# A change to a kernel

A Trainium2 kernel in raw Bass. Each change is traced through the code before it is run; then its result is given, and at the end why.

## The inputs

From the reference program:

~~~python
D_MODEL = 1024
BATCH = 1
SEQ = 1024
DEPTH = 1
DEC_BATCH = 8
DEC_SEQ = 1
PAST_LEN = 1024
PAGE_SIZE = 128
NSA_HEADS = 8
NSA_KV = 2
NSA_GROUP = NSA_HEADS // NSA_KV
NSA_DH = 64
BRANCH_WIDTH = 512
CMP_STRIDE = 16
CMP_BLOCK = 2 * CMP_STRIDE
CMP_HID = 128
SEL_BLOCK = 64
N_SELECT = 16
WINDOW = 512
Q_BLOCK = 128
N_KV_STREAMS = 6
N_CACHE_STREAMS = 4
N_BUCKETS = 32
MAX_DISTANCE = 128
DN_HEADS = 4
DN_DK = 128
DN_DV = 128
DN_CONV = 4
DN_CHUNK = 64
DN_CONV_DIM = DN_HEADS * (2 * DN_DK + DN_DV)
HG_HEADS = 4
HG_DK = 128
HG_DV = 128
HG_CHUNK = 64
N_EXPERTS = 16
N_EXPERT_GROUPS = 4
EXPERTS_PER_GROUP = N_EXPERTS // N_EXPERT_GROUPS
TOP_K = 2
D_EXPERT = 512
MOE_ROW_BLOCK = 128
D_PLE = 256
DEEPNORM_ALPHA = (2 * DEPTH) ** 0.25
DEEPNORM_BETA = (8 * DEPTH) ** -0.25
EPS = 1e-6
NEG = -1e30
D_IN = sum(IN_SPLITS)
kernel_name = 'nsa_deltanet_hgrn2_moe_decoder_step'
~~~

The reference program's inputs, by name, type and shape:

~~~text
x_prompt: float32 [1, 1024, 1024]
x_sample: float32 [8, 1, 1024]
cache_nsa: float32 [1, 80, 128, 4, 2, 64]
state_win: float32 [1, 8, 512, 2, 2, 64]
state_dn_conv: float32 [1, 8, 3, 1536]
state_dn: float32 [1, 8, 4, 128, 128]
state_hg: float32 [1, 8, 4, 128, 128]
page_table: int32 [8, 8]
p_prompt: float32 [1, 1, 1024, 256]
p_sample: float32 [1, 8, 1, 256]
w_in: float32 [1, 1024, 8480]
w_cmp1: float32 [1, 2, 2048, 128]
w_cmp2: float32 [1, 2, 128, 64]
pe_cmp: float32 [1, 2, 32, 64]
dn_conv_w: float32 [1, 4, 1536]
dn_a_log: float32 [1, 4]
dn_dt_bias: float32 [1, 4]
dn_norm_w: float32 [1, 128]
hg_lb_logits: float32 [1, 512]
hg_norm_w: float32 [1, 128]
w_branch: float32 [1, 3, 512, 1024]
w_out: float32 [1, 1024, 1024]
ln1_g: float32 [1, 1024]
ln1_b: float32 [1, 1024]
ln2_g: float32 [1, 1024]
ln2_b: float32 [1, 1024]
w_router: float32 [1024, 16]
router_bias: float32 [16]
w_exp_gate: float32 [1, 16, 1024, 512]
w_exp_up: float32 [1, 16, 1024, 512]
w_exp_down: float32 [1, 16, 512, 1024]
w_ple: float32 [1, 256, 1024]
w_ple_gate: float32 [1, 1024, 1024]
rel_bias: float32 [32, 8]
~~~

## The kernel

This version passes the check below. Parts that the changes do not touch are left out, as marked.

~~~python
from contextlib import ExitStack
import concourse.bass as bass
import numpy as np
# ... lines 4 to 9 stand in the diff
P = 128
D = 1024
KT = D // P
TP = 1024
NB = 8
T = TP + NB
NW = 3
W = T // NW
BLK = 128
NBLK = TP // BLK
DH = 64
GR = 4
G = 2
NH = G * GR
PAST = 1024
# ... lines 25 to 27 left out
STR = 16
NCMP = TP // STR - 1
SELB = 64
NSB = 17
NBUCK = 32
LSEL = 1280
LWIN = 768
NEG = -1e30
# ... lines 36 to 41 stand in the diff
NTT = NBLK + 1
def mid(ap, n):
    return ap.unsqueeze(1).to_broadcast([ap.shape[0], n, ap.shape[1]])
def last(ap, n):
    return ap.unsqueeze(2).to_broadcast([ap.shape[0], ap.shape[1], n])
class Link:
    def __init__(self, eng, sem):
        self.eng, self.sem, self.n = eng, sem, 0
    def __call__(self, ins):
        self.n += 1
        ins.then_inc(self.sem, 1)
        self.eng.wait_ge(self.sem, self.n)
class Semaphores(dict):
    def __init__(self, core, stage):
        self.core, self.stage = core, stage
    def __missing__(self, name):
        self[name] = self.core.sem(f"{self.stage}_{name}")
        return self[name]
class Core:
    def __init__(self, nc, dram):
        self.nc = nc
        self.dram = dram
        self.ps = nc.alloc_psum_tensor("ps", [P, 8, 512], F32)
        self.held = []
    def sem(self, name):
        self.held.append(self.nc.alloc_semaphore(name))
        return self.held[-1]
    def retire(self):
        self.nc.all_engine_barrier()
# ... lines 71 to 76 stand in the diff
    z_ready = c.sem(f"{name}_z_ready")
    z_copied = c.sem(f"{name}_z_copied")
    assert ntiles % 2 == 0
    with nc.sbuf_tensor(f"{name}_w", [P, 2, KT, P], F32) as wb, nc.Block() as block:
        @block.sync
        def _(sp):
            with sp.Fori(0, ntiles // 2) as i:
                for j in range(2):
                    sp.wait_ge(z_ready, 2 * i + j + 1)
                    sp.dma_start(wb[:, j], wt[2 * i + j]).then_inc(w_here[j], 16)
        @block.tensor
        def _(pe):
            pe.sem_inc(z_ready, 2)
            with pe.Fori(0, ntiles // 2) as i:
                for j in range(2):
                    pe.wait_ge(w_here[j], 16 * i + 16)
# ... lines 93 to 99 left out
        def _(act):
            act.sem_inc(z_copied, 2)
            with act.Fori(0, ntiles // 2) as i:
                for j in range(2):
                    act.wait_ge(z_ready, 2 * i + j + 3)
                    act.activation(dst[:, 2 * i + j, :].rearrange("p (n w) -> p n w", n=NW),
                                   ps[:, 3 * j:3 * j + NW, 0:W], ACT.Copy).then_inc(z_copied, 1)
def load_shared(c):
    nc, dr = c.nc, c.dram
    loaded = c.sem("shared_loaded")
    with nc.Block() as block:
        @block.sync
        def _(sp):
            sp.dma_start(c.xT[:], dr["xT"]).then_inc(loaded, 16)
            sp.dma_start(c.ident[:], dr["ident"]).then_inc(loaded, 16)
            sp.wait_ge(loaded, 32)
        @block.vector
        def _(dve):
            dve.memset(c.ones[:], 1.0)
            dve.memset(c.eps[:], EPS)
def small_projection(c, name, dst):
    nc, ps, xT = c.nc, c.ps, c.xT
    w_here, z_ready = c.sem(f"{name}_w_here"), c.sem(f"{name}_z_ready")
    with nc.sbuf_tensor(f"{name}_w", [P, KT, 96], F32) as wb, nc.Block() as block:
        @block.sync
        def _(sp):
            sp.dma_start(wb[:], c.dram["w_small"]).then_inc(w_here, 16)
        @block.tensor
        def _(pe):
            pe.wait_ge(w_here, 16)
            for n in range(NW):
                for k in range(KT):
                    mm = pe.matmul(ps[0:96, n, 0:W], wb[:, k, :], xT[:, k, n * W:(n + 1) * W],
                                   start=(k == 0), stop=(k == KT - 1))
            mm.then_inc(z_ready, 1)
        @block.scalar
        def _(act):
            act.wait_ge(z_ready, 1)
            act.activation(dst[:].rearrange("p (n w) -> p n w", n=NW), ps[0:96, 0:NW, 0:W], ACT.Copy)
def nsa_prepare(c, q, kv, small):
    nc, ps, dr = c.nc, c.ps, c.dram
    s = Semaphores(c, "prep")
    with ExitStack() as ctx:
        rb = ctx.enter_context(nc.sbuf_tensor("prep_rb", [33, NH], F32))
        hot = ctx.enter_context(nc.sbuf_tensor("prep_hot", [33, LSEL + LWIN], F32))
        bv = ctx.enter_context(nc.sbuf_tensor("prep_bv", [NH, LSEL + LWIN], F32))
        block = ctx.enter_context(nc.Block())
# ... lines 147 to 167 left out
        def _(act):
            act.activation(small[0:24, :], small[0:24, :], ACT.Sigmoid).then_inc(s["gate"], 1)
        @block.vector
        def _(dve):
            dve.tensor_scalar(q, q, DH ** -0.5, None, ALU.mult)
            dve.wait_ge(s["gt"], 1)
            dve.tensor_copy(c.gtok[:], ps[:, 4, 0:256].rearrange("p (i h) -> p i h", h=32)[:, :, 0:24])
            dve.wait_ge(s["bias"], 1)
            dve.tensor_copy(bv[:].rearrange("p (n w) -> p n w", n=4), ps[0:NH, 0:4, :]).then_inc(s["biasc"], 1)
def nsa_samples_scores(c, q, kv, Ss, kc, vc):
    nc, ps, dr = c.nc, c.ps, c.dram
    s = Semaphores(c, "ns")
    HB = NB // 2
    with ExitStack() as ctx:
        sb = lambda n, sh, dt=F32: ctx.enter_context(nc.sbuf_tensor(f"ns_{n}", sh, dt))
# ... lines 183 to 192 left out
        block = ctx.enter_context(nc.Block())
# ... lines 194 to 213 left out
        def _(pe):
# ... lines 215 to 219 left out
            def compress(st, g, src, nseq, dst_bank):
                r = slice(g * DH, (g + 1) * DH)
                for t in range(32):
                    lo = t // STR
# ... lines 224 to 328 left out
        sb = lambda n, sh, dt=F32: ctx.enter_context(nc.sbuf_tensor(f"nw_{n}", sh, dt))
# ... lines 330 to 332 left out
        block = ctx.enter_context(nc.Block())
        @block.sync
        def _(sp):
            for b in range(NB):
                if b >= 2:
                    sp.wait_ge(s2["turned"], b - 1)
                sp.dma_start(wk[:, b % 2], dr["state_win"][b].rearrange("(n p) f -> p n f", p=P)[:, :, 0:P]).then_inc(s2[f"in{b % 2}"], 16)
# ... lines 340 to 381 left out
SO_END = SO_CMP + NCMP + 1
def nsa_samples_finish(c, kv, Ss, vc):
    nc, ps, dr = c.nc, c.ps, c.dram
    s = Semaphores(c, "nf")
    BR = ((0, SO_WIN), (SO_WIN, SO_CMP), (SO_CMP, SO_CMP + NCMP))
    with ExitStack() as ctx:
        sb = lambda n, sh, dt=F32: ctx.enter_context(nc.sbuf_tensor(f"nf_{n}", sh, dt))
# ... lines 389 to 394 left out
        own = sb("own", [64, NB])
        gs = sb("gs", [64, 3])
        imap = sb("imap", [NCMP, NSB])
        grp = sb("grp", [64, 64])
        idx = sb("idx", [64, NSB])
# ... lines 400 to 403 left out
        eq = sb("eq", [64, NSB])
        dm = sb("dm", [64, 16])
        pt = sb("pt", [P, 15, 64])
        block = ctx.enter_context(nc.Block())
# ... lines 408 to 424 left out
        def _(dve):
# ... lines 426 to 450 left out
            sel = Ss[:, 0:PAST].rearrange("p (n k) -> p n k", k=SELB)
# ... lines 452 to 513 left out
def nsa_prompt(c, q, kv, kc, vc):
    nc, ps, dr = c.nc, c.ps, c.dram
# ... lines 516 to 518 left out
    with ExitStack() as ctx:
        sb = lambda n, sh, dt=F32: ctx.enter_context(nc.sbuf_tensor(f"np_{n}", sh, dt))
# ... lines 521 to 526 left out
        block = ctx.enter_context(nc.Block())
# ... lines 528 to 530 left out
        def blocks(i):
            ws, ww, wc = widths(i)
            out = [(n * P, P, 0, n) for n in range(i + 1)]
            out += [(ws + n * P, P, 1, max(0, i - 4) + n) for n in range(ww // P)]
            return out + [(ws + ww, wc, 2, 0)]
# ... lines 536 to 549 left out
        def _(pe):
# ... lines 551 to 571 left out
            cnt = [0, 0]
            def turn(n, grp):
# ... lines 574 to 607 left out
        def _(dve):
# ... lines 609 to 611 left out
            turned = np.cumsum([0] + [len(groups(i)) for _, i, _ in steps]).tolist()
# ... lines 613 to 698 left out
def inverse_norm(c, name, x, ntiles, mean, post):
    nc, ps = c.nc, c.ps
    s = Semaphores(c, name)
    with nc.sbuf_tensor(f"{name}_sq", [P, 2, T], F32) as sq, nc.sbuf_tensor(f"{name}_r", [P, 2, T], F32) as rr, nc.Block() as block:
        @block.gpsimd
        def _(pool):
            for m in range(ntiles):
                if m >= 2:
                    pool.wait_ge(s["ss"], m - 1)
                pool.tensor_tensor(sq[:, m % 2], x[:, m], x[:, m], ALU.mult).then_inc(s["sq"], 1)
# ... lines 709 to 728 left out
        def _(dve):
            for m in range(ntiles):
                dve.wait_ge(s["r"], m + 1)
                post(dve, m, rr[:, m % 2]).then_inc(s["done"], 1)
# ... lines 733 to 738 left out
            def _(sp):
                sp.dma_start(w[:], w_in).then_inc(s["in"], 16)
                sp.wait_ge(s["in"], 16)
            @block.scalar
            def _(act):
                for m in range(H4):
                    act.activation(gate[:, m], gate[:, m], ACT.Silu)
# ... lines 746 to 749 left out
            def _(dve):
                for m in range(2):
                    dve.tensor_tensor(o[:, m], o[:, m], gate[:, m], ALU.mult)
            @block.gpsimd
            def _(pool):
                for m in range(2, 4):
                    pool.tensor_tensor(o[:, m], o[:, m], gate[:, m], ALU.mult)
def deltanet_conv(c, z):
    nc, dr = c.nc, c.dram
    NT = 12
    s = Semaphores(c, "cv")
    with ExitStack() as ctx:
        sb = lambda n, sh: ctx.enter_context(nc.sbuf_tensor(f"cv_{n}", sh, F32))
# ... lines 763 to 765 left out
        st = sb("st", [P, NT, 3 + 3 * NB])
        block = ctx.enter_context(nc.Block())
        @block.sync
        def _(sp):
            sp.dma_start(cw[:], dr["conv_w"]).then_inc(s["in"], 16)
            sp.dma_start(hist[:], dr["conv_state"]).then_inc(s["in"], 16)
            sp.wait_ge(s["st"], 2)
            sp.dma_start(dr["o_conv"], st[:]).then_inc(s["out"], 16)
            sp.wait_ge(s["out"], 16)
        @block.gpsimd
        def _(pool):
            pool.wait_ge(s["in"], 32)
            pool.tensor_copy(st[:, :, 0:3], z[:, 0:NT, TP - 3:TP])
            sv = st[:, :, 3:3 + 3 * NB].rearrange("p m (b t) -> p m b t", t=3)
            pool.tensor_copy(sv[:, :, :, 0:2], hist[:, :, :, 1:3]).then_inc(s["st"], 1)
            pool.tensor_copy(sv[:, :, :, 2], z[:, 0:NT, TP:T]).then_inc(s["st"], 1)
        @block.vector
        def _(dve):
# ... lines 784 to 786 left out
            for m in range(NT):
                if m >= 2:
                    dve.wait_ge(s["silu"], m - 1)
                yy = y[:, m % 2]
# ... lines 791 to 799 left out
        def _(act):
            for m in range(NT):
                act.wait_ge(s["y"], m + 1)
                act.activation(z[:, m], y[:, m % 2], ACT.Silu).then_inc(s["silu"], 1)
def deltanet_scalars(c, small, reset, gcol, bcol, egcol, sel):
    nc, ps, dr = c.nc, c.ps, c.dram
    s = Semaphores(c, "ds")
    with ExitStack() as ctx:
        sb = lambda n, sh: ctx.enter_context(nc.sbuf_tensor(f"ds_{n}", sh, F32))
# ... lines 809 to 811 left out
        block = ctx.enter_context(nc.Block())
        a, A = slice(32, 36), small[32:36, :]
        @block.sync
        def _(sp):
            sp.dma_start(par[a], dr["dn_par"]).then_inc(s["in"], 16)
# ... lines 817 to 852 left out
        def _(pe):
            pe.wait_ge(s["g"], 1)
            pe.wait_ge(s["b"], 1)
            for k, r in enumerate((slice(32, 36), slice(64, 68))):
                for i in range(NBLK):
                    t = pe.transpose(ps[:, k, 4 * i:4 * i + 4], small[r, i * BLK:(i + 1) * BLK], c.ident[r, r])
            t.then_inc(s["t"], 1)
def deltanet_prompt(c, z, small, gcol, bcol, egcol, sel, S, o):
    nc, ps, dr = c.nc, c.ps, c.dram
    s = Semaphores(c, "dp")
    C = H4 * P
    with ExitStack() as ctx:
        sb = lambda n, sh: ctx.enter_context(nc.sbuf_tensor(f"dp_{n}", sh, F32))
        up = sb("up", [P, LEV, P])
        lo = sb("lo", [P, 3, P])
        egb, kt, vt, dec, A, AT, at, X, Y, Wm, vn, qg, kd, rhs, qks = (sb(n, [P, C]) for n in (
# ... lines 869 to 871 left out
        block = ctx.enter_context(nc.Block())
# ... lines 873 to 876 left out
        def _(sp):
            sp.dma_start(up[:], dr["up"]).then_inc(s["in"], 16)
            sp.dma_start(lo[:], dr["lo"]).then_inc(s["in"], 16)
# ... lines 880 to 1002 left out
def store_states(c, name, S, out):
    nc = c.nc
    sem = c.sem(f"{name}_stored")
    with nc.Block() as block:
        @block.sync
        def _(sp):
            sp.dma_start(out, S).then_inc(sem, 16)
            sp.wait_ge(sem, 16)
def recurrent_samples(c, name, state_in, state_out, o, q, k, vT, decay, beta=None):
    nc, ps, dr = c.nc, c.ps, c.dram
# ... lines 1013 to 1016 left out
        sb = lambda n, sh: ctx.enter_context(nc.sbuf_tensor(f"{name}_{n}", sh, F32))
# ... lines 1018 to 1022 left out
        block = ctx.enter_context(nc.Block())
        @block.sync
        def _(sp):
            sp.dma_start(S[:], state_in).then_inc(s["in"], 16)
            sp.wait_ge(s["u"], NPR // N)
            sp.dma_start(state_out, S[:]).then_inc(s["out"], 16)
            sp.wait_ge(s["out"], 16)
# ... lines 1030 to 1070 left out
    nc, ps = c.nc, c.ps
# ... lines 1072 to 1074 left out
        def _(pe):
            for k, r in enumerate(rows):
                for h in range(H4):
                    mm = pe.matmul(ps[:, k, h * NB:(h + 1) * NB], sel[r:r + 4, h, :], small[r:r + 4, TP:T], start=True, stop=True)
            mm.then_inc(mmd, 1)
        @block.vector
        def _(dve):
            dve.wait_ge(mmd, 1)
            dve.tensor_copy(dst[:].rearrange("p k h b -> p k (h b)"), ps[:, 0:len(rows), 0:H4 * NB])
def deltanet(c, small):
    nc, dr = c.nc, c.dram
    o = c.oT[1]
    with ExitStack() as ctx:
        sb = lambda n, sh: ctx.enter_context(nc.sbuf_tensor(f"dn_{n}", sh, F32))
        z = sb("z", [P, 16, T])
        gcol, bcol, egcol = sb("gcol", [P, NBLK, H4]), sb("bcol", [P, NBLK, H4]), sb("egcol", [P, NBLK, H4])
        sel = sb("sel", [P, H4, P])
# ... lines 1092 to 1104 left out
def hgrn2(c):
    nc, ps, dr = c.nc, c.ps, c.dram
    o = c.oT[2]
    with ExitStack() as ctx:
        sb = lambda n, sh: ctx.enter_context(nc.sbuf_tensor(f"hg_{n}", sh, F32))
# ... lines 1110 to 1114 left out
        with ExitStack() as c2:
            s2 = lambda n, sh: c2.enter_context(nc.sbuf_tensor(f"hg_{n}", sh, F32))
            up = s2("up", [P, LEV, P])
# ... lines 1118 to 1122 left out
            at = s2("at", [P, NBLK, P])
# ... lines 1124 to 1131 left out
            def _(sp):
                sp.dma_start(up[:], dr["up"]).then_inc(s["in"], 16)
                sp.wait_ge(s["Su"], H4 * NBLK)
                sp.dma_start(dr["o_hg_p"], S[:]).then_inc(s["out"], 16)
                sp.wait_ge(s["out"], 16)
# ... lines 1137 to 1167 left out
            def _(dve):
# ... lines 1169 to 1175 left out
                for h in range(H4):
                    q, k = z[:, h, 0:TP], z[:, 4 + h, 0:TP]
                    G = Gs[:, h % 2]
# ... lines 1179 to 1196 left out
                            dve.tensor_tensor(v(E[:])[:, :, 0], anchor, Gv[:, :, 0], ALU.subtract).then_inc(s["D"], 1)
# ... lines 1198 to 1222 left out
                    dve.tensor_copy(kt[:].rearrange("p (a b) t -> p a (b t)", a=2), ps[:, 6:8, :]).then_inc(s["at"], 1)
# ... lines 1224 to 1273 left out
def merge(c, mT):
    nc, ps, dr = c.nc, c.ps, c.dram
# ... lines 1276 to 1278 left out
    with ExitStack() as ctx:
        sb = lambda n, sh: ctx.enter_context(nc.sbuf_tensor(f"mg_{n}", sh, F32))
        wg = sb("wg", [P, 3, KT, P])
# ... lines 1282 to 1284 left out
        block = ctx.enter_context(nc.Block())
        win = lambda t: t.rearrange("p (n w) -> p n w", n=NW)
        @block.sync
        def _(sp):
            with sp.Fori(0, KT) as m:
                for b in range(3):
                    sp.wait_ge(s["wfree"], 3 * m + b + 1)
                    sp.dma_start(wg[:, b], dr["w_mg"][3 * m + b]).then_inc(wg_here[b], 16)
                    sp.dma_start(wb[:, b], dr["w_br"][3 * m + b]).then_inc(wb_here[b], 16)
# ... lines 1294 to 1321 left out
        def _(dve):
            dve.sem_inc(s["br_read"], 1)
            dve.sem_inc(s["sg_used"], 1)
            with dve.Fori(0, KT) as m:
                for b in range(3):
# ... lines 1327 to 1334 left out
                    if b:
                        dve.tensor_tensor(mT[:, m, :], mT[:, m, :], tmp[:], ALU.add).then_inc(s["link"], 1)
                        dve.wait_ge(s["link"], 2 * m + b)
def rows(t):
    return BLK if t < NBLK else NB
def norm_rows(dve, act_sems, link, y, r, st, gb, n):
    asked, given = act_sems
# ... lines 1342 to 1345 left out
    dve.engine_nop().then_inc(asked, 1)
    dve.wait_ge(given, n + 1)
# ... lines 1348 to 1350 left out
def inverse_root(act, eps, st, r, asked, given, own, n):
    act.wait_ge(asked, n + 1)
    act.activation(st[0:r, 14:15], st[0:r, 13:14], ACT.Ln, bias=eps[0:r]).then_inc(own, 1)
    act.wait_ge(own, n + 1)
    act.activation(st[0:r, 14:15], st[0:r, 14:15], ACT.Exp, scale=-0.5).then_inc(given, 1)
def mix_out(c, mT, y, x1T):
    nc, ps, dr = c.nc, c.ps, c.dram
    s = Semaphores(c, "mo")
    with ExitStack() as ctx:
        sb = lambda n, sh: ctx.enter_context(nc.sbuf_tensor(f"mo_{n}", sh, F32))
        w = sb("w", [P, KT, D])
        gb = sb("gb", [P, 2, D])
        xt = sb("xt", [P, 2, D])
        st = sb("st", [P, 16])
        block = ctx.enter_context(nc.Block())
        @block.sync
        def _(sp):
            sp.dma_start(w[:], dr["w_out"]).then_inc(s["w"], 16)
            for k in range(2):
                sp.dma_start(gb[:, k, :], dr["ln1"][k:k + 1, :].to_broadcast([P, D])).then_inc(s["gb"], 16)
            for t in range(NTT):
                if t >= 2:
# ... lines 1373 to 1378 stand in the diff
            def turn(t):
                r = rows(t)
                pe.wait_ge(s["y"], t + 1)
                if t:
# ... lines 1383 to 1398 left out
        def _(dve):
            link = Link(dve, s["link"])
            dve.wait_ge(s["gb"], 32)
            for t in range(NTT):
# ... lines 1403 to 1405 left out
                yy = y[0:r, t, :]
                dve.scalar_tensor_tensor(yy.rearrange("p (n w) -> p n w", n=2), xt[0:r, t % 2].rearrange("p (n w) -> p n w", n=2), ALPHA,
                                         ps[0:r, 2 * (t % 2):2 * (t % 2) + 2, :], ALU.mult, ALU.add).then_inc(s["read"], 1)
                dve.wait_ge(s["read"], t + 1)
                norm_rows(dve, (s["asked"], s["given"]), link, yy, r, st, gb, t).then_inc(s["y"], 1)
        @block.scalar
        def _(act):
            def copy(t):
                r = rows(t)
                act.wait_ge(s["tr"], t + 1)
                act.activation(x1T[:, :, t * BLK:t * BLK + r].rearrange("p (a b) t -> p a b t", a=2),
                               ps[:, 4:6, :].rearrange("p a (b t) -> p a b t", b=4)[:, :, :, 0:r], ACT.Copy).then_inc(s["trc"], 1)
            for t in range(NTT):
                inverse_root(act, c.eps, st, rows(t), s["asked"], s["given"], s["own"], t)
# ... lines 1420 to 1433 stand in the diff
        gs = sb("gs", [P, NTT, NG])
        grank = sb("grank", [P, NTT, NG])
# ... lines 1436 to 1468 stand in the diff
            for n, (i, j) in enumerate(pairs):
                x, y = bi[:, :, i], bi[:, :, j]
                link(dve.tensor_tensor(a[:], x, y, ALU.add))
                link(dve.tensor_copy(gsv, a[:]) if n == 0 else dve.tensor_tensor(gsv, gsv, a[:], ALU.max))
                dve.tensor_tensor(a[:], y, x, ALU.is_gt)
                link(dve.tensor_tensor(b[:], x, y, ALU.is_ge))
                dve.tensor_tensor(rank[:, :, i], rank[:, :, i], a[:], ALU.add)
                link(dve.tensor_tensor(rank[:, :, j], rank[:, :, j], b[:], ALU.add))
            for i, j in pairs:
                x, y = gs[:, :, i], gs[:, :, j]
                dve.tensor_tensor(a[:, 0:NTT], y, x, ALU.is_gt)
# ... lines 1480 to 1494 stand in the diff
    with ExitStack() as ctx:
        sb = lambda n, sh: ctx.enter_context(nc.sbuf_tensor(f"pl_{n}", sh, F32))
        wg = sb("wg", [P, KT, D])
        wp = sb("wp", [P, 2, D])
        pT = sb("pT", [P, 2, T])
        sg = sb("sg", [P, 2, D])
        block = ctx.enter_context(nc.Block())
        @block.sync
        def _(sp):
            sp.dma_start(pT[:], dr["pT"]).then_inc(s["in"], 16)
            sp.dma_start(wp[:], dr["w_ple"]).then_inc(s["in"], 16)
            sp.dma_start(wg[:], dr["w_ple_gate"]).then_inc(s["in"], 16)
# ... lines 1507 to 1522 left out
        def _(act):
            for t in range(NTT):
# ... lines 1525 to 1528 left out
                act.activation(sg[0:r, t % 2].rearrange("p (n w) -> p n w", n=2), ps[0:r, q:q + 2, :], ACT.Sigmoid).then_inc(s["sig"], 1)
        @block.vector
        def _(dve):
            for t in range(NTT):
                r, q = rows(t), 4 * (t % 2)
                dve.wait_ge(s["sig"], t + 1)
                g = sg[0:r, t % 2].rearrange("p (n w) -> p n w", n=2)
# ... lines 1536 to 1627 stand in the diff
                sp.dma_start(gb[:, k, :], dr["ln2"][k:k + 1, :].to_broadcast([P, D])).then_inc(s["in"], 16)
            for t in range(NTT):
                sp.wait_ge(s["y"], t + 1)
                sp.dma_start(dr["o_y"][t * BLK:t * BLK + rows(t)], y[0:rows(t), t, :]).then_inc(s["out"], 16)
            sp.wait_ge(s["out"], 16 * NTT)
        @block.vector
        def _(dve):
# ... lines 1635 to 1641 stand in the diff
                inverse_root(act, c.eps, st, rows(t), s["asked"], s["given"], s["own"], t)
def attention(c):
    nc = c.nc
    with ExitStack() as ctx:
        sb = lambda n, sh: ctx.enter_context(nc.sbuf_tensor(f"at_{n}", sh, F32))
# ... lines 1647 to 1653 left out
        with nc.sbuf_tensor("at_Ss", [64, SO_END], F32) as Ss:
# ... lines 1655 to 1657 left out
def window_states(c):
    nc, dr = c.nc, c.dram
    sem = c.sem("window_moved")
    with nc.Block() as block:
        @block.sync
        def _(sp):
            sp.dma_start(dr["o_win"], dr["state_win"][:, 1:WIN, :]).then_inc(sem, 16)
            sp.wait_ge(sem, 16)
def layer(nc, dram):
    c = Core(nc, dram)
# ... lines 1668 to 1674 stand in the diff
    c.oT = [outs[:, b * H4:(b + 1) * H4, :] for b in range(3)]
    x1T = c.xT
    y = outs[:].rearrange("p m t -> p (m t)")[:, 0:NTT * D].rearrange("p (t d) -> p t d", d=D)
    load_shared(c)
    window_states(c)
    with nc.sbuf_tensor("small", [96, T], F32) as small:
# ... lines 1681 to 1684 left out
        deltanet(c, small)
        c.retire()
    hgrn2(c)
    c.retire()
# ... lines 1689 to 1698 stand in the diff
    rel = np.log(np.maximum(n, 1).astype(np.float32) / np.float32(exact)) / np.float32(np.log(128 / exact))
    large = np.minimum(exact + (rel * np.float32(NBUCK - exact)).astype(np.int32), NBUCK - 1)
    return np.where(n < exact, n, large)
def constants():
    f = np.float32
    hot = np.zeros((33, LSEL + LWIN), f)
# ... lines 1705 to 1709 left out
    up = np.zeros((P, LEV, P), f)
# ... lines 1711 to 1714 left out
    lo = np.stack([i[None, :] <= i[:, None], i[None, :] < i[:, None], up[:, 0, :].T > 0], 1).astype(f)
    r = np.arange(64)
    own = np.where(r[:, None] // NH == np.arange(NB)[None, :], 0, NEG).astype(f)
    grp = (r[:, None] // GR == r[None, :] // GR).astype(f)
# ... lines 1719 to 1725 stand in the diff
def rows_by_partition(w):
    return np.ascontiguousarray(w.reshape(w.shape[0] // P, P, -1).transpose(1, 0, 2))
def lay_in(a):
    w = a["w_in"][0]
    at = np.cumsum([0, 512, 768, 24, 1536, 4, 4, 512, 512, 512, 512, 512, 3072])
# ... lines 1731 to 1739 left out
    out = {
# ... lines 1741 to 1762 left out
        "w_eu": np.ascontiguousarray(a["w_exp_up"][0].reshape(NE, KT, P, DE).transpose(0, 2, 1, 3)),
        "w_ed": np.ascontiguousarray(a["w_exp_down"][0].reshape(NE, DE // P, P, D).transpose(0, 2, 1, 3)),
        "w_ple": rows_by_partition(a["w_ple"][0]), "w_ple_gate": rows_by_partition(a["w_ple_gate"][0]),
    }
# ... lines 1767 to 1773 stand in the diff
    st = np.asarray(o["o_conv"])
    cp = st[:, :, 0:3].transpose(2, 1, 0).reshape(3, 1536)
    cs = st[:, :, 3:].reshape(P, 12, NB, 3).transpose(2, 3, 1, 0).reshape(NB, 3, 1536)
    y = np.asarray(o["o_y"])
# ... lines 1778 to 1783 left out
def kernel(**inputs):
    import concourse.bacc as bacc
    from concourse.bass_utils import run_bass_kernel_spmd
    nc = bacc.Bacc("TRN2", target_bir_lowering=False, num_devices=1)
    arrays = {f"in_{n}": np.ascontiguousarray(a) for n, a in lay_in({k: np.asarray(v) for k, v in inputs.items()}).items()}
# ... lines 1789 to 1796 stand in the diff
~~~

## The check

Each version is built for the chip and then run in the instruction-level simulator with its race detector on. The run must end, and the outputs must be finite and agree with the reference within bounds. A version can fail by a data race, a semaphore race, a deadlock, NaN or inf, wrong values, a read of memory that it has not written, or a refusal by the build. The simulator fills memory that was never written with NaN and refuses most reads of bytes that still belong to an earlier tile.

## Change 1, to the kernel above

~~~diff
--- before.py
+++ after.py
@@ -4,6 +4,7 @@
 from concourse import mybir
 F32 = mybir.dt.float32
 I32 = mybir.dt.int32
+U32 = mybir.dt.uint32
 ALU = mybir.AluOpType
 ACT = mybir.ActivationFunctionType
 AX = mybir.AxisListType
@@ -36,6 +37,8 @@
 H4 = 4
 LEV = 7
 NE = 16
+TOPK = 2
+EB = (TOPK * T + NE * (P - 1)) // P
 DE = 512
 ALPHA = 2 ** 0.25
 EPS = 1e-6
@@ -71,6 +74,11 @@
         self.nc.clear_and_free_semaphores(self.held)
         self.nc.all_engine_barrier()
         self.held = []
+class Routing:
+    def __init__(self, nc):
+        self.dest = nc.alloc_sbuf_tensor("rt_dest", [P, TOPK, NTT], U32)
+        self.wt = nc.alloc_sbuf_tensor("rt_wt", [P, TOPK, NTT], F32)
+        self.plan = nc.alloc_sbuf_tensor("rt_plan", [1, EB + 1], I32)
 def project(c, name, wt, ntiles, dst):
     nc, ps, xT = c.nc, c.ps, c.xT
     w_here = [c.sem(f"{name}_w_here{j}") for j in range(2)]
@@ -1373,6 +1381,10 @@
                     sp.wait_ge(s["read"], t - 1)
                 sp.dma_start(xt[0:rows(t), t % 2], dr["x"][t * BLK:t * BLK + rows(t)]).then_inc(s["x"], 16)
                 sp.wait_ge(s["x"], 16 * (t + 1))
+            for t in range(NTT):
+                sp.wait_ge(s["y"], t + 1)
+                sp.dma_start(dr["s_x1"][t * BLK:t * BLK + rows(t)], y[0:rows(t), t, :]).then_inc(s["stored"], 16)
+            sp.wait_ge(s["stored"], 16 * NTT)
         @block.tensor
         def _(pe):
             pe.wait_ge(s["w"], 16)
@@ -1420,14 +1432,19 @@
                 if t:
                     copy(t - 1)
             copy(NTT - 1)
-def route(c, x1T, gw):
+def route(c, x1T, rt):
     nc, ps, dr = c.nc, c.ps, c.dram
     s = Semaphores(c, "rt")
     NG = 4
+    FAR = 65536.0
     with ExitStack() as ctx:
-        sb = lambda n, sh: ctx.enter_context(nc.sbuf_tensor(f"rt_{n}", sh, F32))
+        sb = lambda n, sh, dt=F32: ctx.enter_context(nc.sbuf_tensor(f"rt_{n}", sh, dt))
         w = sb("w", [P, KT, NE])
         rb = sb("rb", [P, NE])
+        tri = sb("tri", [P, P])
+        blk = sb("blk", [P, EB])
+        tok = sb("tok", [P, NTT], U32)
+        zero = sb("zero", [P, EB + 1], U32)
         sc = sb("sc", [P, NTT, NE])
         bi = sb("bi", [P, NTT * NG, 4])
         rank = sb("rank", [P, NTT * NG, 4])
@@ -1436,33 +1453,73 @@
         a = sb("a", [P, NTT * NG])
         b = sb("b", [P, NTT * NG])
         su = sb("su", [P, NTT])
+        gw = sb("gw", [P, NTT, NE])
+        at = sb("at", [P, NTT, NE])
+        far = sb("far", [P, NTT, NE])
+        eq = sb("eq", [P, NTT, NE])
+        df = sb("df", [P, TOPK, NTT])
+        cnt = sb("cnt", [P, NE])
+        nb = sb("nb", [P, NE])
+        cum = sb("cum", [P, NE])
+        t16 = sb("t16", [P, NE])
+        past = sb("past", [P, EB, NE])
+        be = sb("be", [P, EB + 1])
         block = ctx.enter_context(nc.Block())
+        sel = rank[:].rearrange("p (t g) e -> p t (g e)", g=NG)
+        fl = lambda t: t.rearrange("p t e -> p (t e)")
         @block.sync
         def _(sp):
             sp.dma_start(w[:], dr["w_router"]).then_inc(s["in"], 16)
             sp.dma_start(rb[:], dr["router_bias"].to_broadcast([P, NE])).then_inc(s["in"], 16)
+            sp.dma_start(tri[:], dr["tri"]).then_inc(s["in"], 16)
+            sp.dma_start(blk[:], dr["blk"]).then_inc(s["in"], 16)
+            sp.dma_start(tok[:], dr["tok"]).then_inc(s["in"], 16)
+            sp.wait_ge(s["zero"], 1)
+            sp.dma_start(dr["s_row"].rearrange("(p n) o -> p (n o)", p=P), zero[:]).then_inc(s["cleared"], 16)
+        @block.gpsimd
+        def _(pool):
+            pool.wait_ge(s["in"], 80)
+            pool.wait_ge(s["cleared"], 16)
+            pool.wait_ge(s["dest"], 1)
+            for k in range(TOPK):
+                for t in range(NTT):
+                    r = rows(t)
+                    pool.indirect_dma_start(dr["s_row"], bass.IndirectOffsetOnAxis(rt.dest[0:r, k, t:t + 1], 0),
+                                            tok[0:r, t:t + 1], None).then_inc(s["scattered"], 16)
+            pool.wait_ge(s["scattered"], 16 * TOPK * NTT)
         @block.tensor
         def _(pe):
-            pe.wait_ge(s["in"], 32)
+            pe.wait_ge(s["in"], 80)
             for t in range(NTT):
                 r = rows(t)
                 for k in range(KT):
                     mm = pe.matmul(ps[0:r, 0, t * NE:(t + 1) * NE], x1T[:, k, t * BLK:t * BLK + r], w[:, k, :], start=(k == 0), stop=(k == KT - 1))
             mm.then_inc(s["mm"], 1)
+            pe.wait_ge(s["sel"], 1)
+            for t in range(NTT):
+                r = rows(t)
+                out = ps[0:r, 1, t * NE:(t + 1) * NE]
+                pe.matmul(out, tri[0:r, 0:r], sel[0:r, t, :], start=True, stop=(t == 0))
+                for u in range(t):
+                    pe.matmul(out, c.ones[:, 0:r], sel[:, u, :], start=False, stop=(u == t - 1))
+            for t in range(NTT):
+                mm = pe.matmul(ps[:, 2, 0:NE], c.ones[0:rows(t), :], sel[0:rows(t), t, :], start=(t == 0), stop=(t == NTT - 1))
+            mm.then_inc(s["counts"], 1)
         @block.scalar
         def _(act):
             act.wait_ge(s["z"], 1)
             act.wait_ge(s["mm"], 1)
-            act.activation(sc[:, 0:NBLK, :].rearrange("p t e -> p (t e)"), ps[:, 0, 0:NBLK * NE], ACT.Sigmoid)
+            act.activation(fl(sc[:, 0:NBLK, :]), ps[:, 0, 0:NBLK * NE], ACT.Sigmoid)
             act.activation(sc[0:NB, NBLK, :], ps[0:NB, 0, NBLK * NE:NTT * NE], ACT.Sigmoid).then_inc(s["sig"], 1)
         @block.vector
         def _(dve):
             link = Link(dve, s["link"])
+            dve.memset(zero[:], 0).then_inc(s["zero"], 1)
             dve.memset(sc[:], 0.5).then_inc(s["z"], 1)
             dve.memset(rank[:], 0.0)
             dve.memset(grank[:], 0.0)
             dve.wait_ge(s["sig"], 1)
-            dve.wait_ge(s["in"], 32)
+            dve.wait_ge(s["in"], 80)
             link(dve.tensor_tensor(bi[:].rearrange("p (t g) e -> p t (g e)", g=NG), sc[:], mid(rb[:], NTT), ALU.add))
             gsv = gs[:].rearrange("p t g -> p (t g)")
             pairs = [(i, j) for i in range(4) for j in range(i + 1, 4)]
@@ -1480,15 +1537,45 @@
                 link(dve.tensor_tensor(b[:, 0:NTT], x, y, ALU.is_ge))
                 dve.tensor_tensor(grank[:, :, i], grank[:, :, i], a[:, 0:NTT], ALU.add)
                 link(dve.tensor_tensor(grank[:, :, j], grank[:, :, j], b[:, 0:NTT], ALU.add))
-            rk, grk = rank[:].rearrange("p t e -> p (t e)"), grank[:].rearrange("p t g -> p (t g)")
+            rk, grk = fl(rank[:]), fl(grank[:])
             dve.tensor_scalar(rk, rk, 2.0, None, ALU.is_lt)
             link(dve.tensor_scalar(grk, grk, 1.0, None, ALU.is_lt))
-            link(dve.tensor_tensor(rank[:], rank[:], last(grk, 4), ALU.mult))
-            g = gw[:].rearrange("p t e -> p (t e)")
-            link(dve.tensor_tensor(g, rk, sc[:].rearrange("p t e -> p (t e)"), ALU.mult))
+            dve.tensor_tensor(rank[:], rank[:], last(grk, 4), ALU.mult).then_inc(s["sel"], 1)
+            dve.wait_ge(s["sel"], 1)
+            link(dve.tensor_tensor(fl(gw[:]), rk, fl(sc[:]), ALU.mult))
             link(dve.tensor_reduce(su[:], gw[:], AX.X, ALU.add))
             link(dve.reciprocal(su[:], su[:]))
             link(dve.tensor_tensor(gw[:], gw[:], last(su[:], NE), ALU.mult))
+            dve.wait_ge(s["counts"], 1)
+            link(dve.tensor_copy(cnt[:], ps[:, 2, 0:NE]))
+            link(dve.tensor_scalar(nb[:], cnt[:], 0.0, None, ALU.is_gt))
+            for k in range(1, NTT):
+                link(dve.tensor_scalar(t16[:], cnt[:], float(k * P), None, ALU.is_gt))
+                link(dve.tensor_tensor(nb[:], nb[:], t16[:], ALU.add))
+            link(dve.tensor_tensor_scan(cum[:], c.ones[:, 0:NE], nb[:], 0.0, ALU.mult, ALU.add))
+            link(dve.tensor_tensor(past[:], last(blk[:], NE), mid(cum[:], EB), ALU.is_ge))
+            link(dve.tensor_reduce(be[:, 0:EB], past[:], AX.X, ALU.add))
+            dve.tensor_scalar(be[:, 0:EB], be[:, 0:EB], NE - 1.0, None, ALU.min)
+            link(dve.tensor_copy(be[:, EB:EB + 1], cum[:, NE - 1:NE]))
+            dve.tensor_copy(rt.plan[:], be[0:1, :])
+            link(dve.tensor_tensor(nb[:], cum[:], nb[:], ALU.subtract))
+            link(dve.tensor_scalar(nb[:], nb[:], float(P), None, ALU.mult))
+            dve.memset(at[:, NBLK, :], 0.0)
+            link(dve.tensor_tensor(at[:, 0:NBLK, :], ps[:, 1, 0:NBLK * NE].rearrange("p (t e) -> p t e", e=NE), mid(nb[:], NBLK), ALU.add))
+            link(dve.tensor_tensor(at[0:NB, NBLK, :], ps[0:NB, 1, NBLK * NE:NTT * NE], nb[0:NB], ALU.add))
+            link(dve.tensor_scalar(fl(far[:]), rk, -FAR, FAR, ALU.mult, ALU.add))
+            link(dve.tensor_tensor(at[:], at[:], far[:], ALU.add))
+            link(dve.tensor_reduce(df[:, 0, :], at[:], AX.X, ALU.min))
+            link(dve.tensor_tensor(eq[:], at[:], last(df[:, 0, :], NE), ALU.is_equal))
+            link(dve.tensor_tensor(eq[:], eq[:], gw[:], ALU.mult))
+            link(dve.tensor_reduce(rt.wt[:, 0, :], eq[:], AX.X, ALU.add))
+            link(dve.tensor_scalar(fl(far[:]), fl(far[:]), -2.0, None, ALU.mult))
+            link(dve.tensor_tensor(at[:], at[:], far[:], ALU.add))
+            link(dve.tensor_reduce(df[:, 1, :], at[:], AX.X, ALU.max))
+            link(dve.tensor_tensor(eq[:], at[:], last(df[:, 1, :], NE), ALU.is_equal))
+            link(dve.tensor_tensor(eq[:], eq[:], gw[:], ALU.mult))
+            link(dve.tensor_reduce(rt.wt[:, 1, :], eq[:], AX.X, ALU.add))
+            dve.tensor_copy(rt.dest[:], df[:]).then_inc(s["dest"], 1)
 def ple(c, x1T, y):
     nc, ps, dr = c.nc, c.ps, c.dram
     s = Semaphores(c, "pl")
@@ -1536,92 +1623,136 @@
                 dve.tensor_tensor(g, g, ps[0:r, q + 2:q + 4, :], ALU.mult).then_inc(s["read"], 1)
                 dve.wait_ge(s["read"], t + 1)
                 dve.scalar_tensor_tensor(y[0:r, t, :], y[0:r, t, :], ALPHA, sg[0:r, t % 2], ALU.mult, ALU.add).then_inc(s["used"], 1)
-def experts(c, x1T, gw, y):
+def experts(c, rt):
     nc, ps, dr = c.nc, c.ps, c.dram
     HT = DE // P
-    wgu_here = [c.sem(f"ex_gate_up_w{j}") for j in range(2)]
-    wd_here = [c.sem(f"ex_down_w{j}") for j in range(2)]
+    w_here = [c.sem(f"ex_w_here{j}") for j in range(2)]
+    row_here = [c.sem(f"ex_row_here{j}") for j in range(2)]
+    x_here = [c.sem(f"ex_x_here{j}") for j in range(2)]
     s = Semaphores(c, "ex")
     with ExitStack() as ctx:
-        sb = lambda n, sh: ctx.enter_context(nc.sbuf_tensor(f"ex_{n}", sh, F32))
+        sb = lambda n, sh, dt=F32: ctx.enter_context(nc.sbuf_tensor(f"ex_{n}", sh, dt))
         wg = sb("wg", [P, 2, KT, DE])
         wu = sb("wu", [P, 2, KT, DE])
         wd = sb("wd", [P, 2, HT, D])
-        aT = sb("aT", [P, HT, T])
+        row = sb("row", [P, 2], U32)
+        xb = sb("xb", [P, 2, D])
+        xT = sb("xT", [P, 2, KT, P])
+        a = sb("a", [P, DE])
+        aT = sb("aT", [P, HT, P])
+        ob = sb("ob", [P, 2, D])
         block = ctx.enter_context(nc.Block())
-        win = lambda t: t.rearrange("p (n w) -> p n w", n=NW)
+        def blocks(eng):
+            n = eng.value_load(rt.plan[0:1, EB:EB + 1], min_val=1, max_val=EB)
+            with eng.Fori(0, EB // 2) as i:
+                for j in range(2):
+                    with eng.If(2 * i + j < n):
+                        yield i, j
         @block.sync
         def _(sp):
-            with sp.Fori(0, NE // 2) as i:
-                for j in range(2):
-                    sp.wait_ge(s["added"], (2 * i + j + 1) * NTT)
-                    sp.dma_start(wg[:, j], dr["w_eg"][2 * i + j]).then_inc(wgu_here[j], 16)
-                    sp.dma_start(wu[:, j], dr["w_eu"][2 * i + j]).then_inc(wgu_here[j], 16)
-                    sp.dma_start(wd[:, j], dr["w_ed"][2 * i + j]).then_inc(wd_here[j], 16)
+            def rows_of(i, j):
+                sp.dma_start(row[:, j:j + 1], dr["s_row"][bass.ds(i * P, P)]).then_inc(row_here[j], 16)
+            rows_of(0, 0)
+            for i, j in blocks(sp):
+                n = 2 * i + j
+                e = sp.value_load(rt.plan[0:1, bass.ds(n, 1)], min_val=0, max_val=NE - 1)
+                sp.wait_ge(s["down"], n + 1)
+                sp.dma_start(wg[:, j], dr["w_eg"][bass.ds(e, 1)].rearrange("o p k n -> p (o k) n")).then_inc(w_here[j], 16)
+                sp.dma_start(wu[:, j], dr["w_eu"][bass.ds(e, 1)].rearrange("o p k n -> p (o k) n")).then_inc(w_here[j], 16)
+                sp.dma_start(wd[:, j], dr["w_ed"][bass.ds(e, 1)].rearrange("o p k n -> p (o k) n")).then_inc(w_here[j], 16)
+                sp.wait_ge(s["turned"], n + 1)
+                rows_of(n + 1, 1 - j)
+        @block.gpsimd
+        def _(pool):
+            def gather(j):
+                pool.indirect_dma_start(xb[:, j, :], None, dr["s_x1"], bass.IndirectOffsetOnAxis(row[:, j:j + 1], 0)).then_inc(x_here[j], 16)
+            pool.wait_ge(row_here[0], 16)
+            gather(0)
+            for i, j in blocks(pool):
+                n = 2 * i + j
+                pool.wait_ge(row_here[1 - j], 16 * i + 16 * (1 + j))
+                pool.wait_ge(s["turned"], n + 1)
+                gather(1 - j)
         @block.tensor
         def _(pe):
-            with pe.Fori(0, NE // 2) as i:
-                for j in range(2):
-                    e = 2 * i + j
-                    pe.wait_ge(wgu_here[j], 32 * i + 32)
-                    pe.wait_ge(s["added"], (e + 2) * NTT)
-                    for h in range(HT):
-                        pe.wait_ge(s["silu"], HT * e + h + 1)
-                        for n in range(NW):
-                            for k in range(KT):
-                                mm = pe.matmul(ps[:, n, 0:W], wg[:, j, k, h * P:(h + 1) * P], x1T[:, k, n * W:(n + 1) * W], start=(k == 0), stop=(k == KT - 1))
-                        mm.then_inc(s["gate"], 1)
-                        pe.wait_ge(s["a"], HT * e + h + 1)
-                        for n in range(NW):
-                            for k in range(KT):
-                                mm = pe.matmul(ps[:, 3 + n, 0:W], wu[:, j, k, h * P:(h + 1) * P], x1T[:, k, n * W:(n + 1) * W], start=(k == 0), stop=(k == KT - 1))
-                        mm.then_inc(s["up"], 1)
-                    pe.wait_ge(s["a"], HT * e + HT + 1)
-                    pe.wait_ge(wd_here[j], 16 * i + 16)
-                    for t in range(NTT):
-                        r = rows(t)
-                        if t >= 4:
-                            pe.wait_ge(s["added"], (e + 2) * NTT + t - 3)
-                        for n in range(2):
-                            for k in range(HT):
-                                mm = pe.matmul(ps[0:r, 2 * (t % 4) + n, :], aT[:, k, t * BLK:t * BLK + r], wd[:, j, k, n * 512:(n + 1) * 512], start=(k == 0), stop=(k == HT - 1))
-                        mm.then_inc(s["down"], 1)
+            pe.sem_inc(s["down"], 2)
+            def turn(i, j):
+                for k in range(KT):
+                    t = pe.transpose(ps[:, k // 4, (k % 4) * P:(k % 4 + 1) * P], xb[:, j, k * P:(k + 1) * P], c.ident[:])
+                t.then_inc(s["turned"], 1)
+            pe.wait_ge(x_here[0], 16)
+            turn(0, 0)
+            for i, j in blocks(pe):
+                n = 2 * i + j
+                pe.wait_ge(s["x_copied"], n + 1)
+                pe.wait_ge(w_here[j], 48 * i + 48)
+                for o, w in ((2, wg), (3, wu)):
+                    for k in range(KT):
+                        mm = pe.matmul(ps[:, o, :], xT[:, j, k, :], w[:, j, k, :], start=(k == 0), stop=(k == KT - 1))
+                    mm.then_inc(s["gate" if o == 2 else "up"], 1)
+                pe.wait_ge(x_here[1 - j], 16 * i + 16 * (1 + j))
+                turn(n + 1, 1 - j)
+                pe.wait_ge(s["a"], n + 1)
+                for k in range(HT):
+                    t = pe.transpose(ps[:, 4, k * P:(k + 1) * P], a[:, k * P:(k + 1) * P], c.ident[:])
+                t.then_inc(s["a_turned"], 1)
+                pe.wait_ge(s["a_copied"], n + 1)
+                pe.wait_ge(s["o_copied"], 2 * n + 2)
+                for o in range(2):
+                    for k in range(HT):
+                        mm = pe.matmul(ps[:, 5 + o, :], aT[:, k, :], wd[:, j, k, o * 512:(o + 1) * 512], start=(k == 0), stop=(k == HT - 1))
+                mm.then_inc(s["down"], 1)
         @block.scalar
         def _(act):
-            act.sem_inc(s["silu"], 1)
-            with act.Fori(0, NE // 2) as i:
-                for j in range(2):
-                    e = 2 * i + j
-                    for h in range(HT):
-                        act.wait_ge(s["gate"], HT * e + h + 1)
-                        if h == 0:
-                            act.wait_ge(s["down"], NTT * e + 1)
-                        act.activation(win(aT[:, h, :]), ps[:, 0:NW, 0:W], ACT.Silu).then_inc(s["silu"], 1)
+            def x_copy(j):
+                act.activation(xT[:, j].rearrange("p (a k) t -> p a (k t)", a=2), ps[:, 0:2, :], ACT.Copy).then_inc(s["x_copied"], 1)
+            act.wait_ge(s["turned"], 1)
+            x_copy(0)
+            for i, j in blocks(act):
+                n = 2 * i + j
+                act.wait_ge(s["gate"], n + 1)
+                act.activation(a[:], ps[:, 2, :], ACT.Silu).then_inc(s["silu"], 1)
+                act.wait_ge(s["turned"], n + 2)
+                x_copy(1 - j)
+                act.wait_ge(s["down"], n + 3)
+                act.wait_ge(s["stored"], 16 * n + 16)
+                act.activation(ob[:, j, 0:512], ps[:, 5, :], ACT.Copy).then_inc(s["o_copied"], 1)
+                act.wait_ge(s["o_copied"], 2 * n + 4)
+                act.dma_start(dr["s_rows"][bass.ds(n * P, P)], ob[:, j, :]).then_inc(s["stored"], 16)
+            n = act.value_load(rt.plan[0:1, EB:EB + 1], min_val=1, max_val=EB)
+            act.wait_ge(s["stored"], 16 * n + 32)
         @block.vector
         def _(dve):
-            dve.sem_inc(s["added"], 2 * NTT)
-            dve.sem_inc(s["a"], 1)
-            dve.sem_inc(s["down"], 1)
-            with dve.Fori(0, NE // 2) as i:
-                for j in range(2):
-                    e = 2 * i + j
-                    for h in range(HT):
-                        dve.wait_ge(s["up"], HT * e + h + 1)
-                        dve.wait_ge(s["silu"], HT * e + h + 2)
-                        dve.tensor_tensor(win(aT[:, h, :]), win(aT[:, h, :]), ps[:, 3:3 + NW, 0:W], ALU.mult).then_inc(s["a"], 1)
-                    for t in range(NTT):
-                        r = rows(t)
-                        dve.wait_ge(s["down"], NTT * e + t + 2)
-                        yy = y[0:r, t, :].rearrange("p (n w) -> p n w", n=2)
-                        dve.scalar_tensor_tensor(yy, ps[0:r, 2 * (t % 4):2 * (t % 4) + 2, :], gw[0:r, t, bass.ds(e, 1)], yy, ALU.mult, ALU.add).then_inc(s["added"], 1)
-def last_norm(c, y):
+            dve.sem_inc(s["o_copied"], 2)
+            dve.sem_inc(s["stored"], 32)
+            for i, j in blocks(dve):
+                n = 2 * i + j
+                dve.wait_ge(s["up"], n + 1)
+                dve.wait_ge(s["silu"], n + 1)
+                dve.tensor_tensor(a[:], a[:], ps[:, 3, :], ALU.mult).then_inc(s["a"], 1)
+                dve.wait_ge(s["a_turned"], n + 1)
+                dve.tensor_copy(aT[:].rearrange("p k t -> p (k t)"), ps[:, 4, :]).then_inc(s["a_copied"], 1)
+                dve.wait_ge(s["down"], n + 3)
+                dve.wait_ge(s["stored"], 16 * n + 16)
+                dve.tensor_copy(ob[:, j, 512:1024], ps[:, 6, :]).then_inc(s["o_copied"], 1)
+def last_norm(c, y, rt):
     nc, dr = c.nc, c.dram
     s = Semaphores(c, "ln")
     with ExitStack() as ctx:
         sb = lambda n, sh: ctx.enter_context(nc.sbuf_tensor(f"ln_{n}", sh, F32))
         gb = sb("gb", [P, 2, D])
         st = sb("st", [P, 16])
+        er = sb("er", [P, TOPK, 3, D])
         block = ctx.enter_context(nc.Block())
+        @block.gpsimd
+        def _(pool):
+            for t in range(NTT):
+                r = rows(t)
+                if t >= 3:
+                    pool.wait_ge(s["added"], t - 2)
+                for k in range(TOPK):
+                    pool.indirect_dma_start(er[0:r, k, t % 3, :], None, dr["s_rows"], bass.IndirectOffsetOnAxis(rt.dest[0:r, k, t:t + 1], 0))\
+                        .then_inc(s[f"rows{t % 3}"], 16)
         @block.sync
         def _(sp):
             for k in range(2):
@@ -1635,7 +1766,13 @@
             link = Link(dve, s["link"])
             dve.wait_ge(s["in"], 32)
             for t in range(NTT):
-                norm_rows(dve, (s["asked"], s["given"]), link, y[0:rows(t), t, :], rows(t), st, gb, t).then_inc(s["y"], 1)
+                r = rows(t)
+                yy = y[0:r, t, :]
+                dve.wait_ge(s[f"rows{t % 3}"], 32 * (t // 3 + 1))
+                link(dve.scalar_tensor_tensor(yy, er[0:r, 0, t % 3, :], rt.wt[0:r, 0, t:t + 1], yy, ALU.mult, ALU.add))
+                dve.scalar_tensor_tensor(yy, er[0:r, 1, t % 3, :], rt.wt[0:r, 1, t:t + 1], yy, ALU.mult, ALU.add).then_inc(s["added"], 1)
+                dve.wait_ge(s["added"], t + 1)
+                norm_rows(dve, (s["asked"], s["given"]), link, yy, r, st, gb, t).then_inc(s["y"], 1)
         @block.scalar
         def _(act):
             for t in range(NTT):
@@ -1668,7 +1805,6 @@
     c.ident = nc.alloc_sbuf_tensor("ident", [P, P], F32)
     c.ones = nc.alloc_sbuf_tensor("ones", [P, P], F32)
     c.eps = nc.alloc_sbuf_tensor("eps", [P, 1], F32)
-    c.gw = nc.alloc_sbuf_tensor("gw", [P, NTT, NE], F32)
     c.xT = nc.alloc_sbuf_tensor("xT", [P, KT, T], F32)
     outs = nc.alloc_sbuf_tensor("outs", [P, 3 * H4, T], F32)
     c.outs = outs
@@ -1689,10 +1825,11 @@
     with nc.sbuf_tensor("mT", [P, KT, T], F32) as mT:
         merge(c, mT)
         mix_out(c, mT, y, x1T)
-    route(c, x1T, c.gw)
+    rt = Routing(nc)
+    route(c, x1T, rt)
     ple(c, x1T, y)
-    experts(c, x1T, c.gw, y)
-    last_norm(c, y)
+    experts(c, rt)
+    last_norm(c, y, rt)
 def bucket(dist):
     n = np.maximum(dist, 0)
     exact = NBUCK // 2
@@ -1719,7 +1856,9 @@
     c0, b0 = np.arange(NCMP) * STR, np.arange(NSB) * SELB
     imap = ((c0[:, None] <= b0[None, :] + SELB - 1) & (c0[:, None] + 2 * STR - 1 >= b0[None, :])).astype(f)
     idx = np.broadcast_to(np.arange(NSB, dtype=f), (64, NSB)).copy()
-    return {"ident": np.eye(P, dtype=f), "hot": hot, "up": up, "lo": lo, "own": own, "grp": grp, "imap": imap, "idx": idx}
+    return {"ident": np.eye(P, dtype=f), "hot": hot, "up": up, "lo": lo, "own": own, "grp": grp, "imap": imap, "idx": idx,
+            "tri": (i[:, None] < i[None, :]).astype(f), "blk": np.broadcast_to(np.arange(EB, dtype=f), (P, EB)).copy(),
+            "tok": (np.arange(NTT)[None, :] * P + i[:, None]).astype(np.uint32)}
 def tiles(w):
     k = w.shape[0] // P
     return np.ascontiguousarray(w.reshape(k, P, -1, P).transpose(2, 1, 0, 3))
@@ -1767,7 +1906,8 @@
     return {**out, **constants()}
 OUTS = {"o_y": (T, D), "o_kvT": (P, 6, T), "o_win": (NB, WIN - 1, 2 * P), "o_conv": (P, 12, 3 + 3 * NB),
         "o_dn_p": (P, H4 * P), "o_dn_s": (P, H4 * NB, P), "o_hg_p": (P, H4, P), "o_hg_s": (P, H4 * NB, P)}
-SCRATCH = {"s_gate": (24, NB), "s_bias": (NH, P, LSEL + LWIN)}
+SCRATCH = {"s_gate": ((24, NB), F32), "s_bias": ((NH, P, LSEL + LWIN), F32), "s_x1": ((T, D), F32),
+           "s_row": (((EB + 1) * P, 1), U32), "s_rows": ((EB * P, D), F32)}
 def lay_out(o):
     kv = np.ascontiguousarray(np.asarray(o["o_kvT"]).transpose(2, 1, 0)).reshape(T, 6, G, DH)
     rows_, win = kv[:, 0:4], kv[:, 4:6]
@@ -1789,8 +1929,8 @@
     dram = {n[3:]: nc.dram_tensor(n, a.shape, mybir.dt.from_np(a.dtype), kind="ExternalInput").ap() for n, a in arrays.items()}
     for n, shape in OUTS.items():
         dram[n] = nc.dram_tensor(f"out_{n}", shape, F32, kind="ExternalOutput").ap()
-    for n, shape in SCRATCH.items():
-        dram[n] = nc.dram_tensor(f"scratch_{n}", shape, F32, kind="Internal").ap()
+    for n, (shape, dt) in SCRATCH.items():
+        dram[n] = nc.dram_tensor(f"scratch_{n}", shape, dt, kind="Internal").ap()
     layer(nc, dram)
     r = run_bass_kernel_spmd(nc, [arrays], core_ids=[0])
     return lay_out({n: r.results[0][f"out_{n}"] for n in OUTS})
~~~

### Trace

1. The hunks in order.
   - New U32, TOPK=2 and EB=(2064+2032)//128=32.
   - `Routing` holds dest, wt and plan in SBUF.
   - `mix_out` stores y to `s_x1` on `s["stored"]`.
   - `route` adds constants, clears `s_row`, and scatters tokens into it. It ranks in PSUM bank 1, counts in bank 2, and computes dest, weights and plan.
   - `experts` is rewritten per block: PSUM banks 0 to 6, paired w, row, xb, xT and ob slots, and semaphores `down`, `turned`, `x_copied`, `o_copied` and `stored`.
   - `last_norm` gathers `s_rows` into `er`, three slots.
   - `gw` goes from the permanent tensors, and scratch tensors gain dtypes.

2. `mix_out`. Is `y` complete when stored? Each DMA waits `s["y"] >= t+1`, and `s["stored"]` is waited only at the full 16*9. No intermediate value is used, so sharing it is harmless.

3. `route`, loads and clearing. Five DMAs give 80, and PE, DVE and Pool all wait for 80. `zero` is 33 columns on 128 partitions, which covers all 4224 rows of `s_row`. The scatters wait `cleared` 16 and `dest` 1. Valid destinations are distinct, and the 18 scatters are waited at 288. Padding rows therefore hold token 0, not unwritten bytes.

4. `route`, PSUM. Bank 1 groups for t=0..8 open and close one after another, so a clearing `start` finds no open group. DVE reads banks 1 and 2 only after `counts`, which is on the last matmul. The Trainium skill (PSUM page) says matmuls complete in program order, so bank 1 is covered as well.

5. `route`, values. `cum` is an inclusive scan of block counts. `past` counts experts whose end is at or before a block, giving its expert, clamped at 15. Destination base is (cum-nb)*128, and adding the strict prefix count gives the row. Unselected entries get +65536 and lose the minimum; after adding -131072*(1-sel) they sit at -65536 plus a small value and lose the maximum. All these integers are below 2^24. The unlinked clamp of `be` is followed by a linked copy on the same engine before `plan` is read. Rows 8 and up of the last tile start from a memset, and their destinations are never used. At most 16 partial blocks keeps the total at or below 32.

6. Space in `experts`, per partition. wg, wu and wd are 98304, row 8, xb and xT 16384, a and aT 4096, ob 8192: 126984. Permanent: ident 512, ones 512, eps 4, xT 33024, outs 49536: 83588. Routing is 72+72+132=276. The sum is 210848 against about 212,800 usable. It fits by about 2,000 bytes, and small alignment padding stays inside that.

7. Rows and gathers. For n=0, `row_here[1] >= 16`; for n=1, `row_here[0] >= 32`; for n=31 (i=15, j=1), `row_here[0] >= 272`, the seventeenth load of slot 0. Row block 32 exists in `s_row`. A new load into slot 1-j waits `turned >= n+1`, so gathers through n are complete. Per-slot semaphores never have two loads in flight. `x_here` uses the same counts and ordering.

8. Weights. `down` starts at 2. Block 2 waits for 3, so block 0's matmuls are done before slot 0 is refilled. Three DMAs share `w_here[j]`, but the wait is the full 48*i+48, and the next triple starts only after that use. Closed.

9. PSUM in the block loop. Turn(n+1) overwrites banks 0 and 1 after `x_copied >= n+1`. Bank 2 for n+1 waits `x_copied >= n+2`, which follows Silu(n) on the scalar queue. Bank 3 is released through `a`, bank 4 through `a_copied`, banks 5 and 6 through `o_copied >= 2n+2`. `a` is rewritten only after `gate` n+2, behind its transposes on PE. No bank is left open.

10. Output count. `o_copied` starts at 2, and both copies of block n lift it to 2n+4 before the store. Neither copy can run early, because both need `down >= n+3`, this block's own matmul. Closed.

11. Output slots. Both copy engines use `wait_ge(s["stored"], 16 * n + 16)` before writing `ob[:, j]`, and the store is `act.dma_start(... ob[:, j, :]).then_inc(s["stored"], 16)`. DVE first adds 32.
   - n=0 waits 16, met; store 0 is issued.
   - n=1 waits 32, met by the initial 32 alone; store 1 is issued without any wait for store 0.
   - n=2 waits 48 and is meant to establish that store 0 has read slot 0.

12. Can 48 arrive without store 0 being complete? Both stores may be in flight on the one semaphore. Eight increments of store 0 and eight of store 1 also give 48. The Trainium skill (DMA page) says exactly this: a DMA's 16 is made of separate engine completions, and with two DMAs in flight on one semaphore a later one fills the count of the earlier; it asks for one semaphore per in-flight slot. Does another wait order them? Between store 0 and store 1 the scalar queue waits on `gate`, `turned`, `down` and `o_copied`, none of which follows a store. Sharing a queue does not order completion. Nothing closes it.

13. At n=2 the Scalar and Vector copies then overwrite `ob[:, 0]` while part of store 0 may still be reading it. The same holds in the middle: at n=16 the wait is 272, meaning 15 stores, while stores 14 and 15 can both be open. The final wait 16n+32 covers all stores and is sound. The 2064 assignments need at least 17 blocks, so n=2 always runs.

14. `last_norm`. Slot t%3 has two gathers, waited at 32*(t//3+1), and the next pair waits `added >= t-2`, releasing t-3. Destinations lie in stored blocks. Closed.

15. Weighing. Routing and the other slot hand-offs close. The intermediate wait on `stored` can be met by different DMA increments, a structural fault on every input. The possible overwrite of `ob` is its consequence, so a semaphore race is forecast ahead of a data race.

Verdict before the run: it fails with a semaphore race (chance of passing: 8 in 100).

### Result

The version failed with a semaphore race.

~~~text
SemaphoreRace: Activation (I-14876) waits for semaphore $158 ex_stored >= 48, which can be met by Activation (I-14888) (incremented it to 48) and also by Activation (I-14923) (incremented it to 64): on hardware the wait may pass after either.
~~~

## Trying a fix

Step 12 found it: I-14888 and I-14923 fit stores 0 and 1, both open on `ex_stored` when Activation's block 2 wait asks for 48. A repair must order each store's increments after the previous store's full count; one wait before the store does so and keeps the final total.

~~~diff
--- before.py
+++ after.py
@@ -1719,4 +1719,5 @@
                 act.activation(ob[:, j, 0:512], ps[:, 5, :], ACT.Copy).then_inc(s["o_copied"], 1)
                 act.wait_ge(s["o_copied"], 2 * n + 4)
+                act.wait_ge(s["stored"], 16 * n + 32)
                 act.dma_start(dr["s_rows"][bass.ds(n * P, P)], ob[:, j, :]).then_inc(s["stored"], 16)
             n = act.value_load(rt.plan[0:1, EB:EB + 1], min_val=1, max_val=EB)
~~~

Before store n the count must be 32+16n, so stores 0 to n-1 have finished and only one store is open. Both engines' waits for 16n+16 then count stores through n-2, and store n-1's increments come after those. Block 0 needs only the initial 32. Both `ob` slots remain in use and no cycle appears, since an issued store needs no other wait. The remaining risk is a fault later in the block loop or in `last_norm` that this message hid. Chance of passing: 85 in 100.

The patched version passed the check.

The run confirms that one wait before each store clears the race and that no later fault shows in the simulator; the patched version was not run on a chip. The patch cures the fault but adds more order than needed: it gives up the overlap of stores n-1 and n. Both waits for `16 * n + 16` become redundant. Activation has already waited for that count before store n-1. DVE's copy of block n comes after its wait for `silu`, and Silu(n) stands behind that wait on Activation's queue. One semaphore per `ob` slot, with the end wait split, would keep the overlap, so the sentence before the run that a repair must order each store after the previous one is too strict.

## Why change 1 failed

The rule is the one on the Trainium skill's DMA page: an intermediate count names a finished DMA only if no other DMA that adds to the same semaphore, and that the count does not wait for in full as well, can be in flight together with it. Before the change `experts` stored nothing: DVE added each result into `y`, and compute increments of `added` released the PSUM banks. By that page a chip is exposed too: `ob[:, 0]` may be overwritten while store 0 still reads it, putting wrong rows in `s_rows`. Not run on a chip.

The trace in hindsight. The forecast of a semaphore race was right. Steps 11 and 12 decided it, and both hold. Step 6 recounts to 210848 bytes, about 2,000 under about 212,800, though it assumes that the left-out lines hold no further permanent tensor; the patched version adds no tensor and builds, which removes the doubt about space. The overwrite of `ob` in step 13 is a consequence of the same fault, and the patched version does not have it. No run shows the overwrite itself.

To carry over. When a double-buffered output gets a store-completion wait that is seeded so the first two trips pass, check whether the stores of both slots share one semaphore; if two can be in flight, an intermediate count does not say which slot is free.
